# A change to a kernel

A Trainium2 kernel in Tile for eight cores. Each change is traced through the code before it is run; then its result is given, and at the end why.

## The inputs

From the reference program:

~~~python
D_MODEL = 1024
BATCH = 1
SEQ = 256
DEPTH = 2
GRID_W = 64
CTX_LEN = 256
D_FF = 2816
FFN_RES = 0.5
N_MOD = 9
RMS_EPS = 1e-6
NA_HEADS = 8
NA_HEAD_DIM = 64
NA_WIDTH = NA_HEADS * NA_HEAD_DIM
NA_KH = 8
NA_KW = 16
SC_WIDTH = D_MODEL // 2
AB_IN = 3 * NA_WIDTH + 3 * SC_WIDTH
AB_OUT = NA_WIDTH + SC_WIDTH
HY_WIDTH = D_MODEL
HY_EMB = 33
HY_BANDS = (HY_EMB - 1) // 2
HY_FFN = 64
HY_TARGET = 1e-2
HY_FAST_PCT = 0.3
HY_SLOW_PCT = 1.5
N_EVEN = (DEPTH + 1) // 2
N_ODD = DEPTH // 2
kernel_name = 'hybrid_na_shortconv_hyena_dit'
_drawn_inputs = setup_float32
def setup_float32(seed: int = 0) -> dict:
    key = jax.random.key(0)
    ks = jax.random.split(key, 26)
    f32 = jnp.float32
    nrm = lambda k, shape: jax.random.normal(k, shape, f32)
    lin = lambda k, shape, fan_in: nrm(k, shape) * fan_in ** -0.5
    return {
        'x': nrm(ks[0], (BATCH, SEQ, D_MODEL)),
        'c': nrm(ks[1], (BATCH, D_MODEL)),
        'ctx': nrm(ks[2], (BATCH, CTX_LEN, D_MODEL)),
        'c_ctx': nrm(ks[3], (D_MODEL,)),
        'w_mod': 0.5 * lin(ks[4], (DEPTH, D_MODEL, N_MOD * D_MODEL), D_MODEL),
        'b_mod': 0.02 * nrm(ks[5], (DEPTH, N_MOD * D_MODEL)),
        'norm_g': 1.0 + 0.05 * nrm(ks[6], (DEPTH, 6, D_MODEL)),
        'ffn_w_gate': lin(ks[7], (DEPTH, 2, D_MODEL, D_FF), D_MODEL),
        'ffn_w_up': lin(ks[8], (DEPTH, 2, D_MODEL, D_FF), D_MODEL),
        'ffn_w_down': lin(ks[9], (DEPTH, 2, D_FF, D_MODEL), D_FF),
        'ab_w_in': lin(ks[10], (N_EVEN, D_MODEL, AB_IN), D_MODEL),
        'na_rpb': 0.1 * nrm(ks[11], (N_EVEN, NA_HEADS, 2 * NA_KH - 1, 2 * NA_KW - 1)),
        'sc_conv_w': lin(ks[12], (N_EVEN, 3, SC_WIDTH), 3),
        'ab_w_out': lin(ks[13], (N_EVEN, AB_OUT, D_MODEL), AB_OUT),
        'hy_w_in': lin(ks[14], (N_ODD, D_MODEL, 3 * HY_WIDTH), D_MODEL),
        'hy_short_w': lin(ks[15], (N_ODD, 3, 3 * HY_WIDTH), 3),
        'hy_f_w1': lin(ks[16], (N_ODD, HY_EMB, HY_FFN), HY_EMB),
        'hy_f_b1': 0.02 * nrm(ks[17], (N_ODD, HY_FFN)),
        'hy_f_w2': lin(ks[18], (N_ODD, HY_FFN, HY_FFN), HY_FFN),
        'hy_f_b2': 0.02 * nrm(ks[19], (N_ODD, HY_FFN)),
        'hy_f_w3': lin(ks[20], (N_ODD, HY_FFN, HY_FFN), HY_FFN),
        'hy_f_b3': 0.02 * nrm(ks[21], (N_ODD, HY_FFN)),
        'hy_f_w4': lin(ks[22], (N_ODD, HY_FFN, 2 * HY_WIDTH), HY_FFN),
        'hy_sin_freq': 1.0 + 0.1 * nrm(ks[23], (N_ODD, HY_FFN)),
        'hy_bias': 0.5 * nrm(ks[24], (N_ODD, HY_WIDTH)),
        'hy_w_out': lin(ks[25], (N_ODD, HY_WIDTH, D_MODEL), HY_WIDTH),
    }
def setup_float32(seed=0):
    import zlib
    import numpy as np
    out = dict(_drawn_inputs(seed))
    spreads = {}
    factors = {'na_rpb': 31.813,
     'hy_f_b1': 5.879,
     'hy_f_b2': 5.167,
     'hy_f_b3': 6.319,
     'ctx': 8.0,
     'c_ctx': 5.461}
    for name, (base, spread) in spreads.items():
        noise = np.random.default_rng([zlib.crc32(name.encode()), seed]).standard_normal(out[name].shape)
        drawn = base * np.exp(spread * noise) if base else spread * noise
        out[name] = __import__('jax').numpy.asarray(drawn.astype(out[name].dtype))
    for name, factor in factors.items():
        out[name] = (out[name] * factor).astype(out[name].dtype)
    return out
def setup_inputs():
    return {k: jnp.asarray(v).astype(jnp.bfloat16) for k, v in setup_float32(0).items()}
~~~

## The kernel

This version passes the check below. Parts that the changes do not touch are left out, as marked.

~~~python
import math
import ml_dtypes
import numpy as np
import concourse.bass as bass
from concourse import mybir
BF = mybir.dt.bfloat16
F32 = mybir.dt.float32
ALU = mybir.AluOpType
AF = mybir.ActivationFunctionType
AX = mybir.AxisListType
GROUPS = [list(range(8))]
R8 = ("core_a", "core_b", "hbm")
D = 1024
EPS = 1e-6
CH = ((0, 128), (128, 128), (256, 96))
def input_shard_spec():
# ... lines 17 to 24 left out
        "sc_conv_w": (None, None, R8),
        "hy_bias": (None, R8),
        "hy_w_out": (None, R8, None),
# ... lines 28 to 36 stand in the diff
    qc = 63 - p % 64
    start = np.clip(qc - 8, 0, 48)
    kc = np.arange(64)
# ... lines 40 to 50 left out
    bands = np.linspace(1e-4, 15, 16)[None, :]
    z = np.concatenate([t, np.cos(bands * w), -np.sin(bands * w)], axis=-1).astype(np.float32).T
    deltas = np.abs(np.linspace(math.log(1e-2) / 1.5, math.log(1e-2) / 0.3, 1024)).astype(np.float32).reshape(1, 1024)
# ... lines 54 to 65 stand in the diff
    with es:
        W = es.enter_context(tc.sbuf_pool(name="wts", bufs=1))
        P = es.enter_context(tc.sbuf_pool(name="work", bufs=2))
        PS = es.enter_context(tc.psum_pool(name="ps", bufs=2))
        def ps(tag, dt=F32):
            return PS.tile([128, 512] if dt == F32 else [128, 1024], dt, tag=tag, name="ps_" + tag)
        NOSYNC = mybir.DependencyInfo(mybir.DependencyClass.NoSync, mybir.DependencyReason.DATA)
        SYNC = mybir.DependencyInfo(mybir.DependencyClass.Sync, mybir.DependencyReason.DATA)
        big = []
        def after(inst, dep, info=NOSYNC):
            tc.add_manual_dep(inst.ins, dep.ins.name, info, reason="order")
        def dma(out, in_):
# ... lines 78 to 136 stand in the diff
                dma(out=own[(i * 2 + h) * 16 : (i * 2 + h) * 16 + 16, :], in_=ins[nm][0, bass.ds(pid * 16 + h * 128, 16), :])
        wab = W.tile([128, 8, 6, 64], BF, name="wab")
        for slot, piece in enumerate((0, 4, 1, 5, 2, 3)):
            bulk(out=wab[:, :, slot, :], in_=ins["ab_w_in"][0, :, bass.ds(pid * 64 + piece * 512, 64)].rearrange("(k p) n -> p k n", p=128))
        late = W.tile([128, 2304], BF, name="late")
        bulk(out=late[:], in_=c_late[:, :])
# ... lines 143 to 147 left out
        for qr in range(4):
            src = bass.AP(rpb.tensor if hasattr(rpb, "tensor") else rpb, (7 - qr) * 31 + 15 - 63, [[1, 64], [31, 4], [1, 64]])
            dma(out=raw[(qr % 2) * 64 : (qr % 2) * 64 + 64, qr // 2, :, :], in_=src)
        scw = W.tile([128, 3], BF, name="scw")
        dma(out=scw[64:128, :], in_=ins["sc_conv_w"][0].rearrange("k p -> p k"))
        wo = W.tile([128, 1024], BF, name="wo")
        bulk(out=wo[0:64, :], in_=ins["ab_w_out"][0, bass.ds(pid * 64, 64), :])
        bulk(out=wo[64:128, :], in_=ins["ab_w_out"][0, bass.ds(pid * 64 + 512, 64), :])
# ... lines 156 to 164 left out
        w4 = W.tile([64, 2, 128], BF, name="w4")
# ... lines 166 to 170 left out
        hyb = W.tile([1, 128], BF, name="hyb")
        dma(out=hyb[:], in_=ins["hy_bias"][:, :])
        delr = W.tile([128, 128], F32, name="delr")
        dma(out=delr[:], in_=c_del[0, bass.ds(pid * 128, 128)].partition_broadcast(128))
        negt = W.tile([128, 2], F32, name="negt")
        dma(out=negt[:], in_=c_negt[:, :])
        why = W.tile([128, 8, 3, 128], BF, name="why")
        for s in range(3):
            bulk(out=why[:, :, s, :], in_=ins["hy_w_in"][0, :, bass.ds(pid * 128 + s * 1024, 128)].rearrange("(k p) n -> p k n", p=128))
        who = W.tile([128, 1024], BF, name="who")
# ... lines 181 to 191 stand in the diff
            return v.unsqueeze(2).to_broadcast([128, v.shape[1], n])
        def exchange(kind, dst, src, pattern, stream):
            with tc.collective(replica_groups=GROUPS, shared_outs=[dst], sems=1, stream=stream) as cc:
                inc = cc.remote_dma_broadcast_einops(dst, src, remote_sem=cc.sems[0], **{kind: pattern})
                cc.wait_inc(cc.sems[0], inc, acquire=[dst])
# ... lines 197 to 201 left out
        class ModGroup:
            def __init__(self, l, parts, ncol, stream):
                self.l, self.parts, self.ncol, self.stream = l, parts, ncol, stream
                self.lo, self.hi = parts[0][0], parts[-1][1]
                self.nb = (self.hi - self.lo) * 8
            def mm(self):
                l, nb, ncol = self.l, self.nb, self.ncol
                pm = ps("m")
                pmv = pm[:, 0 : nb * 2].rearrange("p (j c) -> p j c", c=2)
                for p0, p1 in self.parts:
                    for j in range((p1 - p0) * 8):
                        T.matmul(pmv[:, (p0 - self.lo) * 8 + j, :], wm[l, p0][:, j * 128 : j * 128 + 128], sc[:], start=True, stop=True)
                part = P.tile([128, ncol, nb], F32, tag="part", name=f"part{l}{self.lo}")
                V.tensor_copy(out=part[:], in_=pmv[:, :, 0:ncol].rearrange("p j c -> p c j"))
                self.allp = P.tile([128, 8, ncol * nb], F32, tag="allp", name=f"allp{l}{self.lo}")
                exchange("repeat", self.allp[:], part[:].rearrange("p c j -> p (c j)"), "R p f -> S p R f", self.stream)
            def reduce(self):
                l, nb, ncol = self.l, self.nb, self.ncol
                tot = W.tile([128, ncol, nb], F32, name=f"tot{l}{self.lo}")
                V.tensor_reduce(out=tot[:].rearrange("p c j -> p (c j)"), in_=self.allp[:].rearrange("p r f -> p f r"), axis=AX.X, op=ALU.add)
                V.tensor_add(out=tot[:], in0=tot[:], in1=bmT[:, l, self.lo * 8 : self.hi * 8].unsqueeze(1).to_broadcast([128, ncol, nb]))
                for c in range(ncol):
                    for i in range(self.lo, self.hi):
                        mod[l, i, c] = tot[:, c, (i - self.lo) * 8 : (i - self.lo + 1) * 8]
        def vec_a(l, gi, i, c):
            t = W.tile([128, 8], F32, name=f"va{l}{i}{c}")
            V.scalar_tensor_tensor(out=t[:], in0=mod[l, i, c], scalar=1.0, in1=g_(l, gi), op0=ALU.add, op1=ALU.mult)
            return t
        def vec_w(l, gi, i, c, f):
# ... lines 231 to 296 stand in the diff
                self.sg = P.tile([128, 384], F32, name="sg")
                self.a = P.tile([128, 384], BF, name="act")
            def mm(self, dst, w, chunks):
                for c in chunks:
                    o, m = CH[c]
                    for kb in range(8):
                        T.matmul(dst[:m, c * 128 : c * 128 + 128], w[:, kb, o : o + m], self.hv(kb), start=(kb == 0), stop=(kb == 7))
            def U(self, chunks):
# ... lines 305 to 322 stand in the diff
            def D(self):
                w = wd[self.l, self.f]
                return down([(w[:m, c, :], self.a[:m, c * 128 : c * 128 + 128]) for c, (o, m) in enumerate(CH)], self.stream)
        class Chain:
            def __init__(self, recv, key, w, a, b, stream, last=False):
# ... lines 328 to 340 stand in the diff
                    T.matmul(pm[:, 0:16], ones, sq[:, b, :], start=(b == 0), stop=(b == 7))
                r = P.tile([128, 16], F32, name="rn")
                S.activation(out=r[:], in_=pm[:, 0:16], func=AF.Ln, bias=epst[:])
# ... lines 344 to 362 stand in the diff
            def S2(self):
                h = P.tile([128, 8, 16], BF, name="hsend")
                r2 = self.sums(self.sq2)
                V.tensor_mul(out=self.xa[:], in0=self.xa[:], in1=r2)
                V.tensor_add(out=h[:], in0=self.xa[:], in1=bc(self.b, 16))
                self.send(h)
            def send(self, h):
                self.hall = P.tile([128, 8, 8, 16], BF, tag="hall", name="hall", bufs=5)
                exchange("repeat", self.hall[:], h[:], "R p b t -> S p R b t", self.stream)
            def hv(self, kb):
# ... lines 373 to 406 stand in the diff
            junk = P.tile([128, 1024], BF, tag="k2", name="junk", bufs=4)
            src = xt[k // 2][:, k % 2, :]
            if eng == "act":
                S.activation(out=junk[:], in_=src, func=AF.Square, accum_out=ssq[:, k : k + 1])
# ... lines 411 to 530 stand in the diff
            pv = ps("m", BF)
            T.transpose(pv[:, 0:64], vt[:], ident[:64, :64])
            V.tensor_copy(out=vv[:, blk, :], in_=pv[:, 0:64])
        def inproj(h):
            hv = chx[h].hv
            p1, p2, p3 = ps("g"), ps("u"), ps("y")
# ... lines 537 to 540 left out
        def inproj_evac(h, p1, p2, p3):
            sl = slice(h * 128, h * 128 + 128)
            S.activation(out=gct[64:128, sl], in_=p1[64:128, 0:128], func=AF.Copy)
            S.activation(out=qT[:, sl], in_=p1[0:64, 0:128], func=AF.Copy, scale=0.125)
            V.tensor_copy(out=kT[:, sl], in_=p2[0:64, 0:128])
# ... lines 546 to 565 stand in the diff
        b3 = mod[0, 6, 0]
        w3 = vec_w(0, 5, 8, 0, 0.5)
        cat = W.tile([128, 256], BF, name="cat")
# ... lines 569 to 574 left out
        for h in range(2):
            p = ps("y")
            sl = slice(h * 128, h * 128 + 128)
# ... lines 578 to 591 left out
        for h in range(2):
            sc_ps = scp[h]
            sl = slice(h * 128, h * 128 + 128)
            T.matmul(sc_ps[:, 256:512], qT[:, sl], kT[:, 256:512], start=True, stop=True)
            nm = P.tile([128, 1], F32, name="nm")
            V.tensor_reduce(out=nm[:], in_=sc_ps[:], axis=AX.X, op=ALU.max, negate=True)
            pr = P.tile([128, 512], BF, name="pr")
# ... lines 599 to 601 left out
        recv = {}
        for h in range(2):
            pr, sm = prs[h]
            sl = slice(h * 128, h * 128 + 128)
# ... lines 606 to 617 stand in the diff
            V.tensor_copy(out=cat[0:64, sl], in_=po[0:64, 0:128])
            recv[h] = down([(wo[:], cat[:, sl])], ST[h])
# ... lines 620 to 626 stand in the diff
        def filt_mm(jb):
            pf = ps("m")
            T.matmul(pf[:, 0:256], hd[:, jb * 128 : jb * 128 + 128], w4f[:], start=True, stop=True)
            win = P.tile([128, 128], F32, name="win", bufs=1)
            S.activation(out=win[:], in_=delr[:], func=AF.Exp, scale=negt[:, jb : jb + 1])
# ... lines 632 to 641 stand in the diff
            pk = ps("m")
            pkv = pk[:].rearrange("p (q c) -> p q c", q=4)
            for q in range(4):
                src = fA if q < 2 else fB
                for jb in range(2):
# ... lines 647 to 654 stand in the diff
            psw = ps("m", BF)
# ... lines 656 to 670 stand in the diff
        f = [Ffn(ch[h].hv, 0, 1, ST[h]) for h in range(2)]
        r0 = run(f[0])
        m3.reduce()
        a4 = vec_a(1, 0, 1, 0)
        b4 = mod[1, 0, 0]
# ... lines 676 to 682 left out
        c0 = Chain(r0, (0, 0), w3[:], a4[:], b4, "A")
        r1 = run(f[1], c0)
        c1 = Chain(r1, (0, 1), w3[:], a4[:], b4, "B")
# ... lines 686 to 688 left out
        c0 = Chain(r0, (0, 0), w4v[:], a5[:], b5, "A")
        filt_mm(1)
        r1 = run(f[1], c0)
        c1 = Chain(r1, (0, 1), w4v[:], a5[:], b5, "B")
# ... lines 693 to 700 stand in the diff
                pi = ps(tag)
                for kb in range(8):
# ... lines 703 to 705 left out
        def hy_evac(h, ps3):
            for s, pi in enumerate(ps3):
                dst = pp[:, s, 1 + h * 128 : 129 + h * 128]
                if s == 1:
                    V.tensor_copy(out=dst, in_=pi[:, 0:128])
# ... lines 711 to 721 stand in the diff
        for s, tag in ((1, "u"), (2, "y"), (0, "g")):
            pc = ps(tag)
# ... lines 724 to 727 left out
        S.activation(out=x1s[:], in_=cv[1][:, 0:256], func=AF.Copy)
        uu = W.tile([128, 256], BF, name="uu")
        V.tensor_mul(out=uu[:], in0=cv[2][:, 0:256], in1=x1s[:])
        x0s = W.tile([128, 256], F32, name="x0s")
        S.activation(out=x0s[:], in_=cv[0][:, 0:256], func=AF.Copy)
        pt = ps("m", BF)
# ... lines 734 to 736 left out
        V.tensor_copy(out=uT[:], in_=pt[:, 0:256].rearrange("p (h c) -> p h c", h=2))
        pu = ps("g")
        puv = pu[:].rearrange("p (q c) -> p q c", q=4)
# ... lines 740 to 746 stand in the diff
        V.tensor_mul(out=PB[:], in0=puv, in1=KB[:])
        zz = W.tile([128, 256], BF, name="zz")
        recv = {}
        for h in range(2):
            sl = slice(h * 128, h * 128 + 128)
# ... lines 752 to 760 left out
        r0 = run(f[0])
        c0 = Chain(r0, (0, 0), w6[:], None, None, "A", last=True)
# ... lines 763 to 778 stand in the diff
        output(1, c1)
~~~

## The check

Each version is built for the chip and then run in the instruction-level simulator with its race detector on. The run must end, and the outputs must be finite and agree with the reference within bounds. A version can fail by a data race, a semaphore race, a deadlock, NaN or inf, wrong values, a read of memory that it has not written, or a refusal by the build. The simulator fills memory that was never written with NaN and refuses most reads of bytes that still belong to an earlier tile. Tile gives a tile its slot at its first write; tiles of one tag take their slots in the order in which the code first writes them, while other ready work may be reordered; a deadlock over slots is found when the kernel is built.

## Change 1, to the kernel above

~~~diff
--- before.py
+++ after.py
@@ -28,9 +28,9 @@
     }
 def _constants():
     p = np.arange(128)
-    early = np.zeros((128, 256), np.float32)
+    early = np.zeros((128, 768), np.float32)
     early[:, :128] = np.eye(128)
-    early[:, 128:] = 1.0 / D
+    early[:, 128:256] = 1.0 / D
     late = np.zeros((128, 128 + 128 + 2048), np.float32)
     qrev = (p // 64) * 64 + 63 - p % 64
     late[p, qrev] = 1.0
@@ -54,12 +54,14 @@
     negt = -t.astype(np.float32).reshape(2, 128).T.copy()
     bf = lambda a: np.ascontiguousarray(a).astype(ml_dtypes.bfloat16)
     f = lambda a: np.ascontiguousarray(a).astype(np.float32)
-    return bf(early), bf(late), f(z), f(deltas), f(negt)
+    early = bf(early)
+    early[:33, 256:768] = np.ascontiguousarray(z).view(ml_dtypes.bfloat16)
+    return early, bf(late), f(deltas), f(negt)
 def kernel(tc, ins, outs):
     nc = tc.nc
     out = outs[0]
     V, S, T = nc.vector, nc.scalar, nc.tensor
-    c_early, c_late, c_z, c_del, c_negt = [nc.inline_tensor(a, name=n) for n, a in zip(("k_early", "k_late", "k_z", "k_del", "k_negt"), _constants())]
+    c_early, c_late, c_del, c_negt = [nc.inline_tensor(a, name=n) for n, a in zip(("k_early", "k_late", "k_del", "k_negt"), _constants())]
     pid = nc.partition_id()
     from contextlib import ExitStack
     es = ExitStack()
@@ -78,59 +80,61 @@
             return nc.sync.dma_start(out=out, in_=in_)
         def bulk(out, in_):
             d = dma(out, in_)
-            if len(big) >= 2:
-                after(d, big[-2], SYNC)
+            depth = 3 if len(big) < 12 else 2
+            if len(big) >= depth:
+                after(d, big[-depth], SYNC)
             big.append(d)
-        sched = tc.manual_schedule(engines={mybir.EngineType.PE, mybir.EngineType.Activation, mybir.EngineType.DVE, mybir.EngineType.SP})
+        sched = tc.manual_schedule(engines={mybir.EngineType.PE, mybir.EngineType.Activation, mybir.EngineType.DVE, mybir.EngineType.SP, mybir.EngineType.Pool})
         es.enter_context(sched)
-        G_ = nc.gpsimd
+        pre_le = S.preload_act_table_set("natural_log_exp_and_others")
         cc_t = W.tile([128, 2], BF, name="cc_t")
         dma(out=cc_t[:, 0:1], in_=ins["c"].rearrange("o p -> p o"))
         wm = {}
-        def load_mod(l, p0, p1):
+        def load_mod(l, p0, p1, pieces=2):
             t = wm[l, p0] = P.tile([128, 3072], BF, name="wm", bufs=3)[:, 0 : (p1 - p0) * 1024]
-            n = (p1 - p0) * 512
-            for i in range(2):
+            n = (p1 - p0) * 1024 // pieces
+            for i in range(pieces):
                 bulk(out=t[:, i * n : (i + 1) * n], in_=ins["w_mod"][l, :, p0 * 1024 + i * n : p0 * 1024 + (i + 1) * n])
-        zt = W.tile([33, 256], F32, name="zt")
-        S.dma_start(out=zt[:], in_=c_z[:, :])
-        fw = {}
-        for nm, r in (("1", 33), ("2", 64), ("3", 64)):
-            fw[nm] = W.tile([r, 64], BF, name="fw" + nm)
-            S.dma_start(out=fw[nm][:], in_=ins["hy_f_w" + nm][0])
-        pre_silu = S.preload_act_table_set("silu_and_others")
-        load_mod(0, 0, 2)
+        load_mod(0, 0, 2, 1)
+        xt = [P.tile([128, 2, 1024], BF, tag="xt", name=n) for n in ("xt", "ct")]
+        bulk(out=xt[0][:, 0], in_=ins["x"][0, 0:128])
         dma(out=cc_t[:, 1:2], in_=ins["c_ctx"].rearrange("(p o) -> p o", o=1))
-        big.clear()
-        early = W.tile([128, 256], BF, name="early")
+        early = W.tile([128, 768], BF, name="early")
         dma(out=early[:], in_=c_early[:, :])
         ident, ones = early[:, 0:128], early[:, 128:256]
-        xt = [P.tile([128, 2, 1024], BF, tag="xt", name=n) for n in ("xt", "ct")]
-        for h in range(2):
-            bulk(out=xt[0][:, h], in_=ins["x"][0, h * 128 : h * 128 + 128])
         bmr = W.tile([72, 2, 128], BF, name="bmr")
         dma(out=bmr[:], in_=ins["b_mod"].rearrange("l (j p) -> j l p", p=128))
         ngr = W.tile([96, 128], BF, name="ngr")
         dma(out=ngr[:], in_=ins["norm_g"].rearrange("l i (b p) -> (l i b) p", p=128))
-        fb = W.tile([64, 4], BF, name="fb")
-        for i, nm in enumerate(("hy_f_b1", "hy_f_b2", "hy_f_b3", "hy_sin_freq")):
-            dma(out=fb[:, i : i + 1], in_=ins[nm].rearrange("o p -> p o"))
         wg, wu, wd = {}, {}, {}
+        def load_w(store, nm, key, l, f):
+            t = store[l, f] = W.tile([128, 8, 352], BF, name=f"{nm}{l}{f}")
+            src = ins[key][l, f].rearrange("(k p) n -> p k n", p=128)
+            for i in range(2):
+                bulk(out=t[:, 4 * i : 4 * i + 4], in_=src[:, 4 * i : 4 * i + 4])
         def load_gu(l, f):
-            for store, nm, key in ((wg, "wg", "ffn_w_gate"), (wu, "wu", "ffn_w_up")):
-                t = store[l, f] = W.tile([128, 8, 352], BF, name=f"{nm}{l}{f}")
-                src = ins[key][l, f].rearrange("(k p) n -> p k n", p=128)
-                for i in range(2):
-                    bulk(out=t[:, 4 * i : 4 * i + 4], in_=src[:, 4 * i : 4 * i + 4])
+            load_w(wg, "wg", "ffn_w_gate", l, f)
+            load_w(wu, "wu", "ffn_w_up", l, f)
         def load_d(l, f):
             t = wd[l, f] = W.tile([128, 3, 1024], BF, name=f"wd{l}{f}")
             bulk(out=t[:, 0:2, :], in_=ins["ffn_w_down"][l, f, 0:256].rearrange("(k p) n -> p k n", p=128))
             bulk(out=t[0:96, 2, :], in_=ins["ffn_w_down"][l, f, 256:352])
-        load_gu(0, 0)
-        load_mod(0, 2, 5)
+        load_w(wg, "wg", "ffn_w_gate", 0, 0)
+        bulk(out=xt[0][:, 1], in_=ins["x"][0, 128:256])
+        fw = {}
+        for nm, r in (("1", 33), ("2", 64), ("3", 64)):
+            fw[nm] = W.tile([r, 64], BF, name="fw" + nm)
+        dma(out=fw["1"][:], in_=ins["hy_f_w1"][0])
+        load_w(wu, "wu", "ffn_w_up", 0, 0)
+        fb = W.tile([64, 4], BF, name="fb")
+        for i, nm in enumerate(("hy_sin_freq", "hy_f_b1", "hy_f_b2", "hy_f_b3")):
+            dma(out=fb[:, (i + 3) % 4 : (i + 3) % 4 + 1], in_=ins[nm].rearrange("o p -> p o"))
+        for nm in ("2", "3"):
+            dma(out=fw[nm][:], in_=ins["hy_f_w" + nm][0])
         load_d(0, 0)
         for h in range(2):
             bulk(out=xt[1][:, h], in_=ins["ctx"][0, h * 128 : h * 128 + 128])
+        load_mod(0, 2, 5)
         own = P.tile([64, 1024], BF, name="own", bufs=1)
         for i, nm in enumerate(("x", "ctx")):
             for h in range(2):
@@ -181,11 +185,14 @@
         bulk(out=who[:], in_=ins["hy_w_out"][0])
         load_gu(1, 1)
         load_d(1, 1)
-        tables = {"silu": pre_silu}
         epst = W.tile([128, 1], F32, name="epst")
         V.memset(epst[:], EPS)
-        c43 = W.tile([128, 1], F32, name="c43")
-        V.memset(c43[:], 43.0)
+        warm = W.tile([128, 512], BF, name="warm")
+        V.memset(warm[:], 0.0)
+        def fill(n, cols=512):
+            p = ps("y")
+            for i in range(n):
+                T.matmul(p[:, 0:cols], warm[:, 0:128], warm[:, 0:cols], start=True, stop=True)
         I32 = mybir.dt.int32
         ST = ("A", "B")
         def bc(v, n):
@@ -231,66 +238,55 @@
             t = W.tile([128, 8], F32, name=f"vw{l}{i}{c}")
             V.scalar_tensor_tensor(out=t[:], in0=mod[l, i, c], scalar=f, in1=g_(l, gi), op0=ALU.mult, op1=ALU.mult)
             return t
-        def newton(sl, i):
-            v = W.tile([128, 2], F32, name=f"nv{i}")
-            it = W.tile([128, 2], I32, name=f"ni{i}")
-            yi = W.tile([128, 2], I32, name=f"ny{i}")
-            V.tensor_scalar(out=v[:], in0=ssq[:, sl], scalar1=1.0 / D, scalar2=EPS, op0=ALU.mult, op1=ALU.add)
-            V.tensor_single_scalar(out=it[:], in_=v[:].bitcast(I32), scalar=1, op=ALU.logical_shift_right)
-            V.tensor_scalar(out=yi[:], in0=it[:], scalar1=-1.0, scalar2=float(0x5F3759DF), op0=ALU.mult, op1=ALU.add)
-            y = yi[:].bitcast(F32)
-            for n in range(3):
-                t1 = W.tile([128, 2], F32, name=f"nt{i}{n}")
-                V.tensor_mul(out=t1[:], in0=y, in1=y)
-                V.scalar_tensor_tensor(out=t1[:], in0=t1[:], scalar=-0.5, in1=v[:], op0=ALU.mult, op1=ALU.mult)
-                dst = rr[:, sl] if n == 2 else W.tile([128, 2], F32, name=f"nz{i}{n}")[:]
-                V.scalar_tensor_tensor(out=dst, in0=t1[:], scalar=1.5, in1=y, op0=ALU.add, op1=ALU.mult)
-                y = dst
-        fbf = W.tile([64, 4], F32, name="fbf")
-        fbq = W.tile([64, 3], F32, name="fbq")
+        def rstd(k0, k1):
+            S.activation(out=rr[:, k0:k1], in_=ssq[:, k0:k1], func=AF.Ln, bias=epst[:], scale=1.0 / D)
+            S.activation(out=rr[:, k0:k1], in_=rr[:, k0:k1], func=AF.Exp, scale=-0.5)
+        MAGIC = 1.5 * 2.0**23
+        fbq = W.tile([64, 4], F32, name="fbq")
         fwf = {}
-        for nm, r in (("1", 33), ("2", 64), ("3", 64)):
-            fwf[nm] = W.tile([r, 64], F32, name="fwf" + nm)
-            G_.tensor_copy(out=fwf[nm][:], in_=fw[nm][:])
-        MAGIC = 1.5 * 2.0**23
-        filt = {"hd": zt}
+        filt = {}
+        def filter_prep():
+            for nm, r in (("1", 33), ("2", 64), ("3", 64)):
+                fwf[nm] = W.tile([r, 64], F32, name="fwf" + nm)
+                V.tensor_copy(out=fwf[nm][:], in_=fw[nm][:])
+            V.tensor_scalar(out=fbq[:, 3:4], in0=fb[:, 3:4], scalar1=1.0 / (2 * math.pi), scalar2=None, op0=ALU.mult)
+            V.tensor_scalar(out=fbq[:, 0:3], in0=fb[:, 0:3], scalar1=fbq[:, 3:4], scalar2=None, op0=ALU.mult)
         def filter_mm(i):
             nm = str(i + 1)
             filt["ph"] = ph = ps("m")
-            T.matmul(ph[0:64, 0:256], fwf[nm][:], filt["hd"][:], start=True, stop=True)
+            hd_ = early[0:33, 256:768].bitcast(F32) if i == 0 else filt["hd"][:]
+            T.matmul(ph[0:64, 0:256], fwf[nm][:], hd_, start=True, stop=True)
         def filter_arg(i):
-            ar = W.tile([64, 256], F32, name="ar")
-            S.activation(out=ar[:], in_=filt["ph"][0:64, 0:256], func=AF.Identity, scale=fbf[:, 3:4], bias=fbq[:, i : i + 1])
-            kk = W.tile([64, 256], F32, name="kk")
-            G_.tensor_scalar(out=kk[:], in0=ar[:], scalar1=1.0 / (2 * math.pi), scalar2=MAGIC, op0=ALU.mult, op1=ALU.add)
-            G_.tensor_scalar(out=kk[:], in0=kk[:], scalar1=MAGIC, scalar2=-2 * math.pi, op0=ALU.subtract, op1=ALU.mult)
-            G_.tensor_add(out=ar[:], in0=ar[:], in1=kk[:])
-            G_.tensor_scalar(out=ar[:], in0=ar[:], scalar1=3.14159, scalar2=-3.14159, op0=ALU.min, op1=ALU.max)
+            ar = P.tile([64, 256], F32, name="ar", bufs=1)
+            V.tensor_scalar(out=ar[:], in0=filt["ph"][0:64, 0:256], scalar1=fbq[:, 3:4], scalar2=fbq[:, i : i + 1], op0=ALU.mult, op1=ALU.add)
+            kk = P.tile([64, 256], F32, name="kk", bufs=1)
+            V.tensor_scalar(out=kk[:], in0=ar[:], scalar1=MAGIC, scalar2=MAGIC, op0=ALU.add, op1=ALU.subtract)
+            V.tensor_sub(out=ar[:], in0=ar[:], in1=kk[:])
             filt["ar"] = ar
         def filter_sin(i):
             filt["hd"] = W.tile([64, 256], F32, name=f"hd{i}")
-            S.activation(out=filt["hd"][:], in_=filt["ar"][:], func=AF.Sin)
+            S.activation(out=filt["hd"][:], in_=filt["ar"][:], func=AF.Sin, scale=6.283185)
         PIECES = ((128, 0, 256), (96, 256, 384))
-        def evac(send, y, half):
-            src = y[:].rearrange("p (b s t) -> p b s t", b=4, s=8)
-            dst = send[:, :, half * 4 : half * 4 + 4, :].rearrange("p s b t -> p b s t")
-            S.activation(out=dst[:, 0:2], in_=src[:, 0:2], func=AF.Copy)
-            V.tensor_copy(out=dst[:, 2:4], in_=src[:, 2:4])
-        def down(pairs, stream, mid=None):
+        def down(pairs, stream):
             send = P.tile([128, 8, 8, 16], BF, name="send")
-            for half in range(2):
-                y = ps("y")
-                for b4 in range(4):
-                    b = half * 4 + b4
+            for tag, b0, b1, eng in (("y", 0, 4, "act"), ("y", 4, 6, "dve"), ("u", 6, 8, "act")):
+                y = ps(tag)
+                for b in range(b0, b1):
                     for i, (w, a) in enumerate(pairs):
-                        T.matmul(y[:, b4 * 128 : b4 * 128 + 128], w[:, b * 128 : b * 128 + 128], a, start=(i == 0), stop=(i == len(pairs) - 1))
-                evac(send, y, half)
+                        T.matmul(y[:, (b - b0) * 128 : (b - b0) * 128 + 128], w[:, b * 128 : b * 128 + 128], a, start=(i == 0), stop=(i == len(pairs) - 1))
+                src = y[:, 0 : (b1 - b0) * 128].rearrange("p (b s t) -> p b s t", b=b1 - b0, s=8)
+                dst = send[:, :, b0:b1, :].rearrange("p s b t -> p b s t")
+                if eng == "act":
+                    S.activation(out=dst, in_=src, func=AF.Copy)
+                else:
+                    V.tensor_copy(out=dst, in_=src)
             recv = P.tile([128, 8, 8, 16], BF, name="recv", bufs=3)
             exchange("rearrange", recv[:], send[:], "R p S b t -> S p R b t", stream)
             return recv
         class Ffn:
             def __init__(self, hv, l, f, stream, table=None):
                 self.hv, self.l, self.f, self.stream, self.table = hv, l, f, stream, table
+                self.t = {}
             def G(self):
                 self.g = ps("g")
                 self.mm(self.g, wg[self.l, self.f], (0, 1, 2))
@@ -305,18 +301,22 @@
                 if 0 in chunks:
                     self.u = ps("u")
                 self.mm(self.u, wu[self.l, self.f], chunks)
-            def silu(self, i):
+            def e(self, i):
                 m, lo, hi = PIECES[i]
                 gs = self.g[:m, lo:hi]
                 if self.table == "silu":
                     S.activation(out=self.sg[:m, lo:hi], in_=gs, func=AF.Silu)
                     return
-                t = P.tile([128, 256], F32, name="silt")[:m, 0 : hi - lo]
-                S.activation(out=t, in_=gs, func=AF.Relu, bias=c43[:m])
-                S.activation(out=t, in_=t, func=AF.Exp, bias=c43[:m], scale=-1.0)
+                t = self.t[i] = P.tile([128, 256], F32, name="silt")[:m, 0 : hi - lo]
+                S.activation(out=t, in_=gs, func=AF.Exp, scale=-1.0)
+                V.tensor_scalar_min(out=t, in0=t, scalar1=3.0e38)
+            def lx(self, i):
+                t = self.t[i]
                 S.activation(out=t, in_=t, func=AF.Ln, bias=1.0)
                 S.activation(out=t, in_=t, func=AF.Exp, scale=-1.0)
-                V.tensor_mul(out=self.sg[:m, lo:hi], in0=gs, in1=t)
+            def sgm(self, i):
+                m, lo, hi = PIECES[i]
+                V.tensor_mul(out=self.sg[:m, lo:hi], in0=self.g[:m, lo:hi], in1=self.t[i])
             def act(self, i):
                 m, lo, hi = PIECES[i]
                 V.tensor_mul(out=self.a[:m, lo:hi], in0=self.u[:m, lo:hi], in1=self.sg[:m, lo:hi])
@@ -328,13 +328,14 @@
                 self.recv, self.key, self.w, self.a, self.b, self.stream, self.last = recv, key, w, a, b, stream, last
             def R(self):
                 yp = ps("m")
-                yv = yp[:, 0:128].rearrange("p (b t) -> p b t", b=8)
+                yv = self.yv = yp[:, 0:128].rearrange("p (b t) -> p b t", b=8)
                 for s in range(8):
                     T.matmul(yv, ident, self.recv[:, s], start=(s == 0), stop=(s == 7))
+            def R2(self):
                 self.sq = P.tile([128, 8, 16], BF, name="sq")
-                S.activation(out=self.sq[:], in_=yv, func=AF.Square)
+                S.activation(out=self.sq[:], in_=self.yv, func=AF.Square)
                 self.yw = P.tile([128, 8, 16], F32, name="yw")
-                V.tensor_mul(out=self.yw[:], in0=yv, in1=bc(self.w, 16))
+                V.tensor_mul(out=self.yw[:], in0=self.yv, in1=bc(self.w, 16))
             def sums(self, sq):
                 pm = ps("m")
                 for b in range(8):
@@ -344,19 +345,21 @@
                 S.activation(out=r[:], in_=r[:], func=AF.Exp, scale=-0.5)
                 return r[:].unsqueeze(1).to_broadcast([128, 8, 16])
             def S1(self):
-                r = self.sums(self.sq)
-                V.tensor_mul(out=self.yw[:], in0=self.yw[:], in1=r)
+                self.r1 = self.sums(self.sq)
+            def M(self):
+                V.tensor_mul(out=self.yw[:], in0=self.yw[:], in1=self.r1)
                 xn = P.tile([128, 8, 16], F32, name="xnew", bufs=4)
+                if self.last:
+                    h = P.tile([128, 8, 16], BF, name="hsend")
+                    V.tensor_add(out=h[:], in0=self.yw[:], in1=res[self.key])
+                    self.send(h)
+                    return
                 V.tensor_add(out=xn[:], in0=self.yw[:], in1=res[self.key])
                 res[self.key] = xn[:]
-                if self.last:
-                    h = P.tile([128, 8, 16], BF, name="hsend")
-                    V.tensor_copy(out=h[:], in_=xn[:])
-                    self.send(h)
-                    return
+                self.xn = xn
+            def A(self):
                 self.xa = P.tile([128, 8, 16], F32, name="xa")
-                V.tensor_mul(out=self.xa[:], in0=xn[:], in1=bc(self.a, 16))
-                self.xn = xn
+                V.tensor_mul(out=self.xa[:], in0=self.xn[:], in1=bc(self.a, 16))
             def Q(self):
                 self.sq2 = P.tile([128, 8, 16], BF, name="sq2")
                 S.activation(out=self.sq2[:], in_=self.xn[:], func=AF.Square)
@@ -373,34 +376,48 @@
                 return self.hall[:, :, kb, :]
         def run(F, C=None):
             F.G()
+            F.e(0)
+            F.lx(0)
             if C:
                 C.R()
-            F.silu(0)
+                C.R2()
+            F.sgm(0)
+            F.e(1)
             F.U((0,))
             if C:
                 C.S1()
+                C.M()
+            F.lx(1)
             F.U((1, 2))
-            F.silu(1)
+            F.act(0)
             if C and not C.last:
                 C.Q()
-            F.act(0)
+            F.sgm(1)
             F.act(1)
             if C and not C.last:
+                C.A()
                 C.S2()
             return F.D()
         def chain_all(C):
             C.R()
+            C.R2()
             C.S1()
+            C.M()
             if not C.last:
                 C.Q()
+                C.A()
                 C.S2()
+        fill(7)
         sc = W.tile([128, 2], BF, name="sc")
-        S.activation(out=sc[:], in_=cc_t[:], func=AF.Silu)
-        filter_mm(0)
+        ct_ = W.tile([128, 2], F32, name="ct_")
+        S.activation(out=ct_[:], in_=cc_t[:], func=AF.Exp, scale=-1.0)
+        V.tensor_scalar_min(out=ct_[:], in0=ct_[:], scalar1=3.0e38)
+        S.activation(out=ct_[:], in_=ct_[:], func=AF.Ln, bias=1.0)
+        S.activation(out=ct_[:], in_=ct_[:], func=AF.Exp, scale=-1.0)
+        V.tensor_mul(out=sc[:], in0=ct_[:], in1=cc_t[:])
         m0 = ModGroup(0, [(0, 2)], 2, "A")
         m0.mm()
-        G_.tensor_copy(out=fbf[:], in_=fb[:])
-        G_.tensor_mul(out=fbq[:], in0=fbf[:, 0:3], in1=fbf[:, 3:4].to_broadcast([64, 3]))
+        fill(4)
         ssq = W.tile([128, 4], F32, name="ssq")
         rr = W.tile([128, 4], F32, name="rr")
         def stat(k, eng):
@@ -411,120 +428,139 @@
             else:
                 V.scalar_tensor_tensor(out=junk[:], in0=src, scalar=1.0, in1=src, op0=ALU.mult, op1=ALU.mult, accum_out=ssq[:, k : k + 1])
         stat(0, "act")
-        stat(1, "dve")
-        filter_arg(0)
+        rstd(0, 1)
         pt = ps("m", BF)
         for l in range(2):
             T.transpose(pt[:, l * 72 : l * 72 + 72], bmr[:, l, :], ident[:72, :72])
         T.transpose(pt[:, 144:240], ngr[:], ident[:96, :96])
-        newton(slice(0, 2), 0)
         xns = {}
-        def scale_x(k, eng):
+        def scale_x(k):
             xn = xns[k] = P.tile([128, 1024], BF, tag="k2", name="xn", bufs=4)
-            eng.tensor_scalar(out=xn[:], in0=xt[k // 2][:, k % 2, :], scalar1=rr[:, k : k + 1], scalar2=None, op0=ALU.mult)
+            V.tensor_scalar(out=xn[:], in0=xt[k // 2][:, k % 2, :], scalar1=rr[:, k : k + 1], scalar2=None, op0=ALU.mult)
         xT = {}
-        def transposes(k):
-            xT[k] = ps("g" if k % 2 == 0 else "u", BF)
-            for b in range(8):
-                T.transpose(xT[k][:, b * 128 : b * 128 + 128], xns[k][:, b * 128 : b * 128 + 128], ident)
+        XB = ((0, 5), (5, 8))
+        def transposes(k, tags):
+            xT[k] = [ps(t, BF) for t in tags]
+            for p, (lo, hi) in zip(xT[k], XB):
+                for b in range(lo, hi):
+                    T.transpose(p[:, (b - lo) * 128 : (b - lo) * 128 + 128], xns[k][:, b * 128 : b * 128 + 128], ident)
         h0 = {}
-        def modulate(k, nact):
+        def modulate(k):
             ht = h0[k] = P.tile([128, 8, 128], BF, tag="hall", name=f"h0{k}", bufs=5)
             c = k // 2
-            for b in range(8):
-                src, sv, bv = xT[k][:, b * 128 : b * 128 + 128], a1[c][:, b : b + 1], b1[c][:, b : b + 1]
-                if b % 8 >= 8 - nact:
-                    S.activation(out=ht[:, b, :], in_=src, func=AF.Identity, scale=sv, bias=bv)
-                else:
-                    V.tensor_scalar(out=ht[:, b, :], in0=src, scalar1=sv, scalar2=bv, op0=ALU.mult, op1=ALU.add)
-        scale_x(0, V)
-        scale_x(1, V)
-        transposes(0)
-        transposes(1)
+            for i, (lo, hi) in enumerate(XB):
+                for b in range(lo, hi):
+                    src, sv, bv = xT[k][i][:, (b - lo) * 128 : (b - lo) * 128 + 128], a1[c][:, b : b + 1], b1[c][:, b : b + 1]
+                    if i == 1:
+                        S.activation(out=ht[:, b, :], in_=src, func=AF.Identity, scale=sv, bias=bv)
+                    else:
+                        V.tensor_scalar(out=ht[:, b, :], in0=src, scalar1=sv, scalar2=bv, op0=ALU.mult, op1=ALU.add)
+        def h0v(k):
+            return lambda kb: h0[k][:, kb, :]
+        scale_x(0)
+        transposes(0, "mu")
         V.tensor_copy(out=bmT[:], in_=pt[:, 0:144].rearrange("p (l j) -> p l j", l=2))
         V.tensor_copy(out=ngT[:], in_=pt[:, 144:240])
+        fill(2)
         m0.reduce()
         a1 = [vec_a(0, 0, 1, c) for c in range(2)]
         b1 = [mod[0, 0, c] for c in range(2)]
-        modulate(0, 3)
-        modulate(1, 3)
-        filter_sin(0)
-        def h0v(k):
-            return lambda kb: h0[k][:, kb, :]
+        modulate(0)
+        stat(1, "act")
+        rstd(1, 2)
+        S.preload_act_table_set("silu_and_others")
+        scale_x(1)
         fx = [Ffn(h0v(k), 0, 0, ST[k % 2], "silu" if k < 2 else None) for k in range(4)]
         res = {}
-        F = fx[0]
+        recv = {}
+        fx[0].G()
+        transposes(1, "mu")
+        fx[0].e(0)
+        fx[0].e(1)
+        modulate(1)
+        fx[0].U((0, 1, 2))
+        fx[0].act(0)
+        fx[0].act(1)
+        filter_prep()
+        filter_mm(0)
+        filter_arg(0)
+        filter_sin(0)
+        fx[1].G()
+        fx[1].e(0)
+        fx[1].e(1)
+        filter_mm(1)
+        filter_arg(1)
+        filter_sin(1)
+        recv[0] = fx[0].D()
+        filter_mm(2)
+        filter_arg(2)
+        filter_sin(2)
+        hd = filt["hd"]
+        S.preload_act_table_set("natural_log_exp_and_others")
+        fx[1].U((0, 1, 2))
+        fx[1].act(0)
+        fx[1].act(1)
+        stat(2, "dve")
+        recv[1] = fx[1].D()
+        rstd(2, 3)
+        scale_x(2)
+        transposes(2, "mu")
+        modulate(2)
+        stat(3, "act")
+        rstd(3, 4)
+        pt = ps("m", BF)
+        for b in range(8):
+            T.transpose(pt[:, b * 64 : b * 64 + 64], own[:, b * 128 : b * 128 + 128], ident[:64, :64])
+        rest = W.tile([128, 4, 8, 16], F32, name="rest")
+        V.tensor_copy(out=rest[:], in_=pt[:, 0:512].rearrange("p (b k q) -> p k b q", b=8, k=4))
+        for i in range(2):
+            for h in range(2):
+                res[i, h] = rest[:, i * 2 + h]
+        scale_x(3)
+        F = fx[2]
         F.G()
-        F.silu(0)
+        F.e(0)
+        F.lx(0)
+        F.sgm(0)
+        F.e(1)
+        m1 = ModGroup(0, [(2, 5)], 2, "B")
+        m1.mm()
         F.U((0, 1, 2))
-        F.silu(1)
+        F.lx(1)
+        F.sgm(1)
         F.act(0)
         F.act(1)
-        filter_mm(1)
-        m1 = ModGroup(0, [(2, 5)], 2, "B")
-        m1.mm()
-        filter_arg(1)
-        recv = {}
-        recv[0] = F.D()
-        filter_sin(1)
-        F = fx[1]
-        F.G()
-        F.silu(0)
-        F.silu(1)
-        filter_mm(2)
-        filter_arg(2)
-        F.U((0, 1, 2))
+        transposes(3, "mg")
+        modulate(3)
+        recv[2] = F.D()
         m1.reduce()
         w1 = [vec_w(0, 1, 2, c, 0.5) for c in range(2)]
         a2 = [vec_a(0, 2, 4, c) for c in range(2)]
         b2 = [mod[0, 3, c] for c in range(2)]
-        F.act(0)
-        F.act(1)
-        filter_sin(2)
-        hd = filt["hd"]
-        tables["le"] = S.preload_act_table_set("natural_log_exp_and_others")
-        stat(2, "dve")
-        stat(3, "act")
-        pt = ps("m", BF)
-        for b in range(8):
-            T.transpose(pt[:, b * 64 : b * 64 + 64], own[:, b * 128 : b * 128 + 128], ident[:64, :64])
-        rest = W.tile([128, 4, 8, 16], F32, name="rest")
-        recv[1] = F.D()
-        V.tensor_copy(out=rest[:], in_=pt[:, 0:512].rearrange("p (b k q) -> p k b q", b=8, k=4))
-        for i in range(2):
-            for h in range(2):
-                res[i, h] = rest[:, i * 2 + h]
-        newton(slice(2, 4), 1)
-        scale_x(2, G_)
-        scale_x(3, V)
-        transposes(2)
-        modulate(2, 3)
         chx = [Chain(recv[h], (0, h), w1[0][:], a2[0][:], b2[0], ST[h]) for h in range(2)]
-        recv[2] = run(fx[2], chx[0])
-        transposes(3)
-        modulate(3, 3)
-        recv[3] = run(fx[3], chx[1])
-        chc = [Chain(recv[2 + h], (1, h), w1[1][:], a2[1][:], b2[1], ST[h]) for h in range(2)]
+        chc = [Chain(recv[2], (1, 0), w1[1][:], a2[1][:], b2[1], "A")]
+        recv[3] = run(fx[3], chx[0])
+        chc.append(Chain(recv[3], (1, 1), w1[1][:], a2[1][:], b2[1], "B"))
         qT = W.tile([64, 256], BF, name="qT")
         kT = W.tile([64, 512], BF, name="kT")
         vv = W.tile([128, 4, 64], BF, name="vv")
         gb = W.tile([128, 256], BF, name="gb")
         gx = W.tile([128, 258], BF, name="gx")
         gct = W.tile([128, 256], F32, name="gct")
-        G_.memset(gx[64:128, 0:1], 0.0)
-        G_.memset(gx[64:128, 257:258], 0.0)
+        V.memset(gx[64:128, 0:1], 0.0)
+        V.memset(gx[64:128, 257:258], 0.0)
         bm = W.tile([128, 2, 4, 64], BF, name="bm")
         m01b = m01.unsqueeze(1).to_broadcast([128, 8, 64])
         mnegb = mneg.unsqueeze(1).to_broadcast([128, 8, 64])
         rawv = raw[:].rearrange("p h r c -> p (h r) c")
         bmv = bm[:].rearrange("p h r c -> p (h r) c")
-        G_.tensor_mul(out=bmv, in0=rawv, in1=m01b)
-        G_.tensor_add(out=bmv, in0=bmv, in1=mnegb)
+        V.tensor_mul(out=bmv, in0=rawv, in1=m01b)
+        V.tensor_add(out=bmv, in0=bmv, in1=mnegb)
         dg = W.tile([128, 3, 64], BF, name="dg")
         scf = W.tile([128, 3], F32, name="scf")
-        G_.tensor_copy(out=scf[64:128, :], in_=scw[64:128, :])
+        V.tensor_copy(out=scf[64:128, :], in_=scw[64:128, :])
         for k in range(3):
-            G_.tensor_scalar(out=dg[64:128, k, :], in0=early[64:128, 64:128], scalar1=scf[64:128, k : k + 1], scalar2=None, op0=ALU.mult)
+            V.tensor_scalar(out=dg[64:128, k, :], in0=early[64:128, 64:128], scalar1=scf[64:128, k : k + 1], scalar2=None, op0=ALU.mult)
         def v_finish(src, blk):
             vt = P.tile([64, 128], BF, name="vt")
             V.tensor_copy(out=vt[:], in_=src)
@@ -546,20 +582,35 @@
             V.tensor_mul(out=gx[64:128, 1 + h * 128 : 129 + h * 128], in0=p2[64:128, 0:128], in1=gct[64:128, sl])
             S.activation(out=gb[64:128, sl], in_=p3[64:128, 0:128], func=AF.Copy)
             v_finish(p3[0:64, 0:128], h)
+        m2 = ModGroup(0, [(5, 7), (7, 9)], 1, "A")
+        C, C2 = chx[1], chc[0]
+        C.R()
+        C.R2()
+        C2.R()
+        C2.R2()
+        C.S1()
+        C.M()
+        C2.S1()
+        C2.M()
+        C.Q()
+        C2.Q()
+        C.A()
+        C.S2()
+        C2.A()
+        C2.S2()
         pA = inproj(0)
-        chc[0].R()
         inproj_evac(0, *pA)
-        m2 = ModGroup(0, [(5, 7), (7, 9)], 1, "A")
-        chc[0].S1()
-        chc[0].Q()
-        chc[0].S2()
         m2.mm()
+        C = chc[1]
+        C.R()
+        C.R2()
+        C.S1()
+        C.M()
+        C.Q()
+        C.A()
+        C.S2()
         pB = inproj(1)
         inproj_evac(1, *pB)
-        chc[1].R()
-        chc[1].S1()
-        chc[1].Q()
-        chc[1].S2()
         m2.reduce()
         w2 = vec_w(0, 3, 5, 0, 1.0)
         a3 = vec_a(0, 4, 7, 0)
@@ -606,12 +657,15 @@
             V.reciprocal(out=sm[:], in_=sm[:])
             di = P.tile([128, 128], BF, name="di")
             V.tensor_scalar(out=di[:], in0=ident, scalar1=sm[:], scalar2=None, op0=ALU.mult)
-            pT = ps("g")
-            for kb in range(4):
-                T.matmul(pT[:, kb * 128 : kb * 128 + 128], pr[:, kb * 128 : kb * 128 + 128], di[:], start=True, stop=True)
             pTs = P.tile([128, 512], BF, name="pTs")
-            S.activation(out=pTs[:, 0:256], in_=pT[:, 0:256], func=AF.Copy)
-            V.tensor_copy(out=pTs[:, 256:512], in_=pT[:, 256:512])
+            for i, tag in enumerate(("g", "u")):
+                pT = ps(tag)
+                for kb in range(2):
+                    T.matmul(pT[:, kb * 128 : kb * 128 + 128], pr[:, (2 * i + kb) * 128 : (2 * i + kb) * 128 + 128], di[:], start=True, stop=True)
+                if i == 0:
+                    S.activation(out=pTs[:, 0:256], in_=pT[:, 0:256], func=AF.Copy)
+                else:
+                    V.tensor_copy(out=pTs[:, 256:512], in_=pT[:, 0:256])
             po = ps("m")
             for kb in range(4):
                 T.matmul(po[0:64, 0:128], vv[:, kb, :], pTs[:, kb * 128 : kb * 128 + 128], start=(kb == 0), stop=(kb == 3))
@@ -620,7 +674,7 @@
         m3 = ModGroup(1, [(0, 3), (3, 6), (6, 9)], 1, "A")
         ch = [Chain(recv[h], (0, h), w2[:], a3[:], b3, ST[h]) for h in range(2)]
         w4f = W.tile([64, 256], F32, name="w4f")
-        G_.tensor_copy(out=w4f[:], in_=w4[:].rearrange("p d c -> p (d c)"))
+        V.tensor_copy(out=w4f[:], in_=w4[:].rearrange("p d c -> p (d c)"))
         fA = W.tile([128, 2, 128], BF, name="fA")
         fB = W.tile([128, 2, 128], BF, name="fB")
         ffs = {}
@@ -632,10 +686,10 @@
             ff = P.tile([128, 2, 128], F32, name="ff", bufs=1)
             V.tensor_mul(out=ff[:], in0=pf[:, 0:256].rearrange("p (d c) -> p d c", d=2), in1=win[:].unsqueeze(1).to_broadcast([128, 2, 128]))
             if jb == 0:
-                G_.memset(ff[0:1, 1, :], 0.0)
-                G_.tensor_add(out=ff[0:1, 0, :], in0=ff[0:1, 0, :], in1=hyb[:])
-            G_.tensor_add(out=fA[:, jb, :], in0=ff[:, 0, :], in1=ff[:, 1, :])
-            G_.tensor_sub(out=fB[:, jb, :], in0=ff[:, 0, :], in1=ff[:, 1, :])
+                V.memset(ff[0:1, 1, :], 0.0)
+                V.tensor_add(out=ff[0:1, 0, :], in0=ff[0:1, 0, :], in1=hyb[:])
+            V.tensor_add(out=fA[:, jb, :], in0=ff[:, 0, :], in1=ff[:, 1, :])
+            V.tensor_sub(out=fB[:, jb, :], in0=ff[:, 0, :], in1=ff[:, 1, :])
         KA = W.tile([128, 4, 128], F32, name="KA")
         KB = W.tile([128, 4, 128], F32, name="KB")
         def filt_dft():
@@ -647,8 +701,8 @@
                     T.matmul(pkv[:, q, :], fwdc[:, jb, q * 128 : q * 128 + 128], src[:, jb, :], start=(jb == 0), stop=(jb == 1))
             S.activation(out=KA[:, 0:2, :], in_=pkv[:, 0:2, :], func=AF.Copy, scale=1.0 / 256)
             S.activation(out=KB[:, 0:2, :], in_=pkv[:, 2:4, :], func=AF.Copy, scale=1.0 / 256)
-            G_.tensor_copy(out=KA[:, 2:4, :], in_=KA[:, 0:2, :])
-            G_.tensor_scalar(out=KB[:, 2:4, :], in0=KB[:, 0:2, :], scalar1=-1.0, scalar2=None, op0=ALU.mult)
+            V.tensor_copy(out=KA[:, 2:4, :], in_=KA[:, 0:2, :])
+            V.tensor_scalar(out=KB[:, 2:4, :], in0=KB[:, 0:2, :], scalar1=-1.0, scalar2=None, op0=ALU.mult)
         hsw = W.tile([128, 9], F32, name="hsw")
         hdg = W.tile([128, 9, 128], BF, name="hdg")
         def hy_short():
@@ -656,15 +710,21 @@
             T.transpose(psw[:, 0:9], hsr[:], ident[:9, :9])
             V.tensor_copy(out=hsw[:], in_=psw[:, 0:9])
             for k in range(9):
-                G_.tensor_scalar(out=hdg[:, k, :], in0=ident, scalar1=hsw[:, k : k + 1], scalar2=None, op0=ALU.mult)
-        def second_pair(c0, c1, fill=None):
+                V.tensor_scalar(out=hdg[:, k, :], in0=ident, scalar1=hsw[:, k : k + 1], scalar2=None, op0=ALU.mult)
+        def second_pair(c0, c1):
             c0.R()
+            c0.R2()
             c0.S1()
+            c0.M()
             c0.Q()
+            c0.A()
             c1.R()
+            c1.R2()
             c0.S2()
             c1.S1()
+            c1.M()
             c1.Q()
+            c1.A()
             c1.S2()
         second_pair(*ch)
         m3.mm()
@@ -693,8 +753,8 @@
         hy_short()
         filt_dft()
         pp = W.tile([128, 3, 258], BF, name="pp")
-        G_.memset(pp[:, :, 0:1], 0.0)
-        G_.memset(pp[:, :, 257:258], 0.0)
+        V.memset(pp[:, :, 0:1], 0.0)
+        V.memset(pp[:, :, 257:258], 0.0)
         def hy_in(h, c):
             out = []
             for s, tag in enumerate(("g", "u", "y")):
@@ -711,11 +771,14 @@
                 else:
                     S.activation(out=dst, in_=pi[:, 0:128], func=AF.Copy)
         c1.R()
+        c1.R2()
+        c1.S1()
+        c1.M()
+        c1.Q()
+        c1.A()
         p0 = hy_in(0, c0)
-        c1.S1()
+        c1.S2()
         hy_evac(0, p0)
-        c1.Q()
-        c1.S2()
         p1 = hy_in(1, c1)
         hy_evac(1, p1)
         cv = {}
@@ -740,7 +803,6 @@
         for q in range(4):
             for h in range(2):
                 T.matmul(puv[:, q, :], fwdc[:, h, q * 128 : q * 128 + 128], uT[:, h, :], start=(h == 0), stop=(h == 1))
-        us = P.tile([128, 4, 128], BF, name="us", bufs=1)
         PA = W.tile([128, 4, 128], BF, name="PA")
         PB = W.tile([128, 4, 128], BF, name="PB")
         V.tensor_mul(out=PA[:], in0=puv, in1=KA[:])
@@ -763,16 +825,19 @@
         r1 = run(f[1], c0)
         c1 = Chain(r1, (0, 1), w6[:], None, None, "B", last=True)
         def output(h, c):
-            pt = ps("g" if h == 0 else "u", BF)
             hc = P.tile([128, 8, 128], BF, tag="k2", name="hc", bufs=4)
             hcv = hc[:].rearrange("p b (r t) -> p r b t", r=8)
             V.tensor_copy(out=hcv[:, :, 0:4, :], in_=c.hall[:, :, 0:4, :])
             S.activation(out=hcv[:, :, 4:8, :], in_=c.hall[:, :, 4:8, :], func=AF.Copy)
-            for b in range(8):
-                T.transpose(pt[:, b * 128 : b * 128 + 128], hc[:, b, :], ident)
             ot = P.tile([128, 1024], BF, tag="k2", name="ot", bufs=4)
-            S.activation(out=ot[:, 0:512], in_=pt[:, 0:512], func=AF.Copy)
-            V.tensor_copy(out=ot[:, 512:1024], in_=pt[:, 512:1024])
+            for i, tag in enumerate("gu"):
+                pt = ps(tag, BF)
+                for b in range(4):
+                    T.transpose(pt[:, b * 128 : b * 128 + 128], hc[:, i * 4 + b, :], ident)
+                if i == 0:
+                    S.activation(out=ot[:, 0:512], in_=pt[:, 0:512], func=AF.Copy)
+                else:
+                    V.tensor_copy(out=ot[:, 512:1024], in_=pt[:, 0:512])
             dma(out=out[0, h * 128 : h * 128 + 128, :], in_=ot[:])
         output(0, c0)
         chain_all(c1)
~~~

### Trace

1. The hunks, in order.
- `_constants`: `early` grows to [128,768]; `z` goes into columns 256:768 as raw bytes; `c_z` goes.
- `bulk`: depth 3 for the first 12, and `big.clear()` goes. Pool joins `manual_schedule`. Loads are reordered and the ACT-queue DMAs move to SP.
- `c43` and `tables` go; `warm` and `fill` (tag "y") come.
- `newton` becomes `rstd`; the filter functions move from Pool to V, with `ar`/`kk` in P at bufs=1.
- `down` uses three tiles (y, y, u); `evac` goes.
- `silu` splits into `e`/`lx`/`sgm`; `Chain` gains `R2`, `M`, `A`; `run` is reordered.
- The opening is reordered; `transposes` takes two tags.
- Attention transposes use g and u; Pool ops become V; `second_pair`, the tail and `output` are restaged.

2. Packed constant. `z` is float32 (33,256); contiguous and viewed as bf16 it is (33,512), which fits `early[:33, 256:768]`. The assignment follows `bf(early)`, so no cast alters the bits. The DMA has bf16 on both sides. `early[0:33, 256:768].bitcast(F32)` is [33,256] at byte 512, which is 4-byte aligned. Some low halves may look like bf16 NaNs, but no compute reads them as bf16: `ident` and `ones` use columns 0:256, and `dg` uses 64:128.

3. Filter argument. `fb` columns: i=0 (sin_freq) gives (0+3)%4=3; b1, b2, b3 give 0, 1, 2. `fbq[:,3]` is freq/2π and `fbq[:,0:3]` is b·freq/2π, so `ar` is the phase in turns. Does adding and subtracting MAGIC in one instruction still round? The Trainium skill's VectorE page gives fp32 internal compute, so the sum rounds at 1.5·2^23 to an integer. `ar - kk` is within ±0.5, and scale 6.283185 gives at most 3.1415925. The clamp is not missed. `ar` at bufs=1: trip 1's V write needs `filter_sin(0)`'s read, already queued on S before it.

4. `m` slots (two banks), in write order: #1 pm of m0, #2 pt, #3 xT0, #4 xT1, #5 to #7 filter, with #7 after `recv[0]`. #3 needs the `part` copy. #4 needs the `bmT`/`ngT` copies, queued on V before `modulate(0)`. #5 needs V's `modulate(0)`, #6 V's `modulate(1)`, #7 `filter_arg(0)`. Then #8 xT2 needs `filter_arg(1)`, #9 own-transposes `filter_arg(2)`, #10 m1 `modulate(2)`, #11 xT3 the `rest` copy, #12 chx0.R the m1 `part` copy, #13 sums `modulate(3)`. Each reader precedes the new writer in the code.

5. `u` slots: xT0, xT1, fx0.u, fx0.D, fx1.u, fx1.D, xT2, fx2.u, fx2.D. fx0.u needs xT0 (S in `modulate(0)`); fx0.D needs xT1; fx1.u needs `act` of fx0; xT2 needs fx1's `act`; fx2.D needs xT2's S reads. For `g`: fx0, fx1, fx2, xT3, fx3; xT3 needs fx1's Silu reads and fx3 needs fx2's `sgm(1)`. No cycle. `fill` tiles have no reader, so they free after their last matmul.

6. Can `run` lock engines against each other? S queues e0, lx0, Square, e1, sums Ln/Exp, lx1. V queues min0, yw, sgm0, min1, M, act0. lx0 awaits min0, the first V item. Square awaits R's matmuls, queued after G. The sums matmuls follow U((0,)) and need Square, ahead of lx1. `act(0)` follows U((1,2)), so chunks 0 and 1 of u exist. `silt` at bufs 2 holds t[0] and t[1]; t[0] frees at `sgm(0)`.

7. Chains in pairs: C.R and C2.R fill both `m` banks. Does C.S1 stall? It needs C's yp released; both readers are in `R2`, queued before. C2.S1 likewise. `rn` bufs 2: C.S2's third needs C's `M` read, done. `recv` bufs 3: recv[3] needs recv[0], read by chx0.R inside the same `run` before `D`. `hall` bufs 5: four h0 tiles and chx0's hall fit, then chx1, chc0, chc1 take slots of spent h0 tiles. `xnew`: chc results are free by `ch[0].M`, so its new tile need not take the residual it reads.

8. Pool in program order. Pool compute is now on V, so Pool is left with whatever the exchanges place there. All cores run the same order, and each exchange's input comes from earlier code; a blocked wait does not precede its own send. Stream A: m0, recv0, recv2, chx0, chc0, m2; stream B: recv1, m1, recv3, chx1, chc1. No cycle is visible.

9. V now waits for `raw`, `late` and `scw` before chx1's `R2`. Could a `wm` load block SP ahead of them? The fourth `wm` needs m0.mm and the fifth m1.mm, both ahead of these V ops. The sixth needs m2.mm, behind them; the printed `raw` and `scw` loads follow closely on `wab` and `late`. Lines 143–147 are left out, so nothing there is assumed. m1.mm itself needs only its own `wm` load, wd, ctx, own and earlier gates, all printed ahead.

10. Activation sets. The ln/exp preload covers sc and `rstd(0,1)`, `rstd(1,2)`; silu is preloaded before fx0.e; Sin runs under silu as formerly; ln/exp is restored before `rstd(2,3)` and fx2. Only fx0 and fx1 carry "silu".

11. Overflow: `exp(-g)` would need g below about −88. c_ctx at scale 5.461 reaches roughly 20, and gate values are of order ten after normalisation. The min at 3.0e38 caps Ln's input at about that value. The σ form exp(−ln(1+e^−g)) is right.

12. Operands. `sgm` and `act` have one PSUM input each. The V forms of `dg`, `scf`, `gx` all start at partition 64; `ff[0:1]` and `hyb` at 0. V may read and write these SBUF tiles. In `output`, `ot` halves come from separate g and u tiles. `down` covers b 0:4, 4:6, 6:8 of `send`. `bulk`'s `big[-depth]` has at least three entries when depth is 3.

13. Names: `zt`, `fbf`, `c43`, `newton`, `G_`, `evac` have no printed remaining use; left-out lines are untouched and unseen. `xns`, `a1`, `b1`, `res`, `recv` are bound before use.

14. Weighing: no step reached a fault. The riskiest new access is the float32 view of `early`, closed by matching byte width and the assignment after the cast; next is the V wait on `raw`, ahead of the sixth `wm` load on the printed order. The forecast is that the check is passed.

Verdict before the run: it passes the check (chance of passing: 77 in 100).

### Result

The version produced NaN or inf.

~~~text
concourse.bass_interp.WorkerFailure: Worker process crashed during simulation: 1 (exit code 1), 2 (exit code 1), 3 (exit code 1), 4 (exit code 1), 6 (exit code 1), 7 (exit code 1), 8 (exit code 1)
Worker 1 raised bass_rust.NonfiniteError: k_early has 228 nan elements, 0.23193359375%
(The other workers' errors are in this exception's `raised`, and on stderr.)
~~~

## Trying a fix

The message says that the inline constant `k_early` has 228 NaN elements, 0.23193359375%. The change widened it to 128 × 768 = 98304 elements, and 228/98304 is that share. `bf(early)` is finite; `early[:33, 256:768] = np.ascontiguousarray(z).view(ml_dtypes.bfloat16)` sets the fault off. Low halves of float32 values have arbitrary bits, and 228 form bfloat16 NaNs. Step 2 foresaw such halves but dismissed them because no compute reads them as bf16; the constant itself is declared bf16 and is refused as data. A repair can declare it in a dtype in which every element is finite, with the same bytes. Float32 does: z is finite, the identity's pairs are 0, 0x3F80 or 0x3F800000, and the pairs of 1/1024 are 0x3A803A80. Both ends of the one DMA then need float32.

~~~diff
--- before.py
+++ after.py
@@ -57,5 +57,5 @@
     early = bf(early)
     early[:33, 256:768] = np.ascontiguousarray(z).view(ml_dtypes.bfloat16)
-    return early, bf(late), f(deltas), f(negt)
+    return early.view(np.float32), bf(late), f(deltas), f(negt)
 def kernel(tc, ins, outs):
     nc = tc.nc
@@ -101,5 +101,5 @@
         dma(out=cc_t[:, 1:2], in_=ins["c_ctx"].rearrange("(p o) -> p o", o=1))
         early = W.tile([128, 768], BF, name="early")
-        dma(out=early[:], in_=c_early[:, :])
+        dma(out=early[:].bitcast(F32), in_=c_early[:, :])
         ident, ones = early[:, 0:128], early[:, 128:256]
         bmr = W.tile([72, 2, 128], BF, name="bmr")
~~~

The constant becomes a finite float32 (128, 384) array with unchanged bytes, and the tile's float32 view is also [128, 384], so the DMA neither casts nor grows. The bf16 reads of columns 0:256 and the float32 read of 256:768 stay as they are. New risks are a DMA written through a bitcast view and a check of the tile by its own bf16 dtype. The restaged slots and waits have not run yet and may hide a second fault. Chance of passing: 71 in 100.

The patched version passed the check.

The run confirms that the constant passes when declared float32; the patched version was not run on a chip. The same bytes reach the same places, so the program does as before and only the check is quiet. The tile `early` stays bf16 and its columns 256:768 still hold the NaN patterns, which no printed line reads as bf16. The packing is kept and nothing is given up; no other printed constant is packed so.

## Why change 1 failed

The deciding rule, with which the message and the run agree, is that what a DMA copy reads is tested for finite values in the dtype of the view through which it is read; here the DMA reads the whole constant through `c_early[:, :]`, with no bitcast and so as bf16. Before the change `z` was the float32 constant `c_z`, loaded into the float32 tile `zt`, so its halves were never elements of their own.

On a chip the bytes would be copied without a cast and read as float32, so only the checker objects (not run).

The trace in hindsight. Step 2 went wrong. It saw the deciding fact, "Some low halves may look like bf16 NaNs", and closed it with "no compute reads them as bf16". That assumed finiteness is tested only on operands of compute instructions. The check's list of failures names "NaN or inf" without that limit, and the DMA that loads `early` reads the array as bf16 through `c_early[:, :]`, before any `bitcast(F32)`. The tile was not the trouble: in the patched version it is still bf16 and passes.

A count on the host of the NaNs in the bf16 view of `z` would have shown them beforehand. Even without it, 8448 low halves, 8192 of them from sines and cosines, with about one 16-bit pattern in 256 being a bf16 NaN, make some nearly certain.

Step 14 then named the float32 view of `early` as the riskiest access and closed it by byte width and by the assignment after the cast, which settle alignment and unchanged bits and not finiteness. The first run ended at this constant during simulation, so the build, which finds a deadlock over slots, had already passed, but its message says nothing of the races or values of the later steps; the patched version passed with their hunks in place, though no run tested one of them alone.

To carry over. When a change packs float32 data into a bf16 constant, check that every element is finite in the dtype of each view through which a DMA or an instruction reads it, not only in the bitcast that the matmul reads.
